# A change to a kernel

A Trainium2 kernel in raw Bass. Each change is traced through the code before it is run; then its result is given, and at the end why.

## The inputs

From the reference program:

~~~python
D_MODEL = 1024
BATCH = 1
SEQ = 512
DEPTH = 1
HEAD_DIM = 64
RWKV_WIDTH = D_MODEL // 2
RWKV_HEADS = RWKV_WIDTH // HEAD_DIM
DECAY_LORA = 64
ICLR_LORA = 64
RWKV_GN_EPS = 64e-5
NSA_WIDTH = D_MODEL // 4
NSA_HEADS = NSA_WIDTH // HEAD_DIM
N_BRANCH = 3
CMP_BLOCK = 32
CMP_STRIDE = 16
SEL_BLOCK = 64
SEL_TOPK = 16
WINDOW = 512
MEM_LEN = 256
MEM_WIDTH = D_MODEL // 4
MEM_HEADS = 4
MEM_HEAD_DIM = MEM_WIDTH // MEM_HEADS
MIX_WIDTH = RWKV_WIDTH + NSA_WIDTH + MEM_WIDTH
ROPE_THETA = 500000.0
ROPE_DIM = HEAD_DIM // 4
Q_BLOCK = 128
NORM_EPS = 1e-6
NEG_INF = -1e30
FORCE_SCORE = 1e4
RWKV_SIZES = (RWKV_WIDTH, RWKV_WIDTH, RWKV_WIDTH, RWKV_WIDTH, DECAY_LORA, ICLR_LORA)
NSA_SIZES = (NSA_WIDTH, NSA_WIDTH, NSA_HEADS * N_BRANCH) + (HEAD_DIM,) * 6
MEM_SIZES = (MEM_WIDTH, MEM_WIDTH)
RWKV_COLS = sum(RWKV_SIZES)
NSA_COLS = sum(NSA_SIZES)
MEM_COLS = sum(MEM_SIZES)
IN_COLS = RWKV_COLS + NSA_COLS + MEM_COLS
DEPTH_2 = 2
CHUNK = 64
QBLOCK = 128
EPS = 1e-6
SB_DH = 64
def setup_inputs(seed=0):
    out = dict(first_inputs(seed))
    for name, value in second_inputs(seed + 1).items():
        if name != "x":
            out[name + "_2"] = value
    return out
def setup_inputs(seed=0):
    import zlib
    import numpy as np
    out = dict(_drawn_inputs(seed))
    spreads = {}
    factors = {'rwkv_w_up': 8.0,
     'rwkv_k_k': 3.803,
     'rwkv_ln_w': 3.191,
     'rwkv_ln_b': 6.769,
     'nsa_gate_b': 4.463,
     'nsa_out_g': 2.962,
     'mem_out_g': 2.835,
     'ev_norm_2': 3.02,
     'diff_lq1_2': 8.0,
     'diff_subln_2': 5.265,
     'mla_g_cq_2': 8.0,
     'mla_g_ckv_2': 8.0,
     'od_norm_2': 6.231,
     'xa_norm_2': 8.0,
     'xa_mem_norm_2': 8.0,
     'final_norm_2': 2.845}
    for name, (base, spread) in spreads.items():
        noise = np.random.default_rng([zlib.crc32(name.encode()), seed]).standard_normal(out[name].shape)
        drawn = base * np.exp(spread * noise) if base else spread * noise
        out[name] = jnp.asarray(drawn.astype(out[name].dtype))
    for name, factor in factors.items():
        out[name] = (out[name] * factor).astype(out[name].dtype)
    return out
~~~

## The kernel

This version passes the check below. Parts that the changes do not touch are left out, as marked.

~~~python
from contextlib import ExitStack
import concourse.bass as bass
from concourse import mybir
F32 = mybir.dt.float32
F32R = mybir.dt.float32r
ALU = mybir.AluOpType
ACT = mybir.ActivationFunctionType
AX = mybir.AxisListType.X
P = 128
MARKS = []
T = 512
ND = 8
DECAY_C = 0.6065306597126334
# ... lines 14 to 30 left out
    at, out = 0, {}
# ... lines 32 to 35 left out
POFF, PN = offsets(PCOLS)
COFF, CN = offsets(CCOLS)
class Estimate:
    def __init__(self):
        self.at, self.last, self.dma, self.record, self.replay, self.picks = {}, 0.0, 0.0, False, False, []
    def run(self, eng, toks, cost):
        start = max([eng.free] + [self.at.get((id(s), v), 0.0) + 0.35 for s, v in toks])
        eng.free = start + cost
        self.last = max(self.last, eng.free)
        return eng.free
class Meter:
    def __init__(self, fixed, each):
        self.fixed, self.each = fixed, each
# ... lines 49 to 53 left out
    def activation(self, out, in_, func, bias=0.0, scale=1.0, accum_out=None):
        return self.size(out) + (0.2 if accum_out is not None else 0.0)
    def tensor_tensor(self, out, in0, in1, op):
        return self.size(out)
    def scalar_tensor_tensor(self, out, in0, scalar, in1, op0, op1):
        return self.size(out)
# ... lines 60 to 71 left out
class Engine:
    def __init__(self, eng, sem, link, est, cost):
        self.eng, self.sem, self.link = eng, sem, link
        self.est, self.cost, self.free = est, cost, 0.0
        self.count, self.seen = 0, {}
        self.n = 0
    def wait(self, *toks):
        need = {}
        def walk(t):
# ... lines 81 to 86 left out
            if t[0] is self.sem and not self.link:
# ... lines 88 to 90 left out
        for key, (sem, value) in need.items():
            if self.seen.get(key, 0) < value:
                self.seen[key] = value
                if self.eng is not None:
                    self.eng.wait_ge(sem, value)
        return list(need.values())
    def op(self, fn, *toks):
        if self.link and self.count:
            self.wait((self.sem, self.count))
        need = self.wait(*toks)
        self.count += 1
        self.est.at[(id(self.sem), self.count)] = self.est.run(self, need, fn(self.cost))
        if self.eng is not None:
# ... lines 104 to 117 stand in the diff
        self.ap, self.free, self.kind = ap, [], "own"
    def __getitem__(self, key):
        return self.ap[key]
class Pool:
    def __init__(self, aps):
        self.items = [Buf(a) for a in aps]
        self.low = len(aps)
    def get(self):
        assert self.items, "no free buffer"
        b = self.items.pop(0)
        self.low = min(self.low, len(self.items))
        return b
# ... lines 130 to 135 stand in the diff
def schedule(est, pe, pools, profiles, jobs):
    jobs = list(jobs)
# ... lines 138 to 160 left out
        held, peak, _ = profiles[job.key][job.at]
# ... lines 162 to 164 left out
        held, _, stage = rows[chosen.at]
# ... lines 166 to 198 left out
        est.last = 0.0
# ... lines 200 to 207 left out
def drive(gen):
    for _ in gen:
        pass
def plan(env, order):
    est = env.est
    S, V, A, G, PE = env.S, env.V, env.A, env.G, env.PE
# ... lines 214 to 221 stand in the diff
    def run(*jobs):
        schedule(est, PE, [pool, psum, stats], env.profiles, jobs)
    def shared(bufs, n):
        left, toks = [n], []
# ... lines 226 to 232 left out
    def C(name):
        o, n = COFF[name]
        return cst[:, o:o + n]
    def PV(name, i=0, n=1):
        o, _ = POFF[name]
        return pv[:, o + i:o + i + n]
    dcount = {}
    def load(dst, src, key, *toks):
        sem = sems[key]
        need = S.wait(*toks)
        dcount[key] = dcount.get(key, 0) + 16
        start = max([est.dma] + [est.at.get((id(s_), v), 0.0) for s_, v in need])
        est.dma = start + dst.free_size() * dst.shape[0] * 4 / 330e3
        est.at[(id(sem), dcount[key])] = est.dma + 2.0
# ... lines 247 to 253 stand in the diff
        e.wait(c_ok)
    seen, ready = [], {}
    for n, ra in enumerate(raw.items):
        ra.idx = n
    def convert(n):
# ... lines 259 to 261 left out
        hi, lo = w.ap[:, 0:1024], w.ap[:, 1024:2048]
        t1 = A.op(lambda e: e.activation(hi, ra[:, :], ACT.Copy), t, w.free)
        t2 = V.op(lambda e: e.tensor_tensor(lo, ra[:, :], hi.bitcast(F32), ALU.subtract), t1)
        raw.put(ra, t1, t2)
        ready[n] = (w, [t1, t2])
    def weight(name, u):
        n = len(seen)
        seen.append((name, u))
        if order is None:
            w, ra = wr.items[0], raw.items[0]
            A.op(lambda e: e.activation(w.ap[:, 0:1024], ra[:, :], ACT.Copy))
            V.op(lambda e: e.tensor_tensor(w.ap[:, 0:1024], ra[:, :], ra[:, :], ALU.subtract))
            return w, []
        assert order[n] == (name, u)
        for m in range(n, min(n + env.look, len(order))):
            if m not in ready and m not in done_units:
                convert(m)
        done_units.add(n)
        return ready.pop(n)
    done_units = set()
    def drop(w, *toks):
        if order is not None:
            wr.put(w, *toks)
# ... lines 285 to 288 left out
    def mm(out, lhsT, rhs, start, stop):
        def f(e):
            return e.matmul(out, lhsT, rhs, start=start, stop=stop, skip_group_check=True)
        n = 1
        for x in rhs.shape[1:]:
            n *= x
        f.cost = max(max(n, 32) / 2400 * (1 if rhs.dtype == F32R else 4), lhsT.shape[1] / 1200) + 0.003
        return f
    def tr(out, in_):
        def f(e):
            n = in_.shape[0]
# ... lines 300 to 312 stand in the diff
        return fns
    def split_scaled(src, scale, hi, lo, *toks):
        t1 = A.op(lambda e: e.activation(hi, src, ACT.Copy, scale=scale), *toks)
        t2 = V.op(lambda e: e.scalar_tensor_tensor(out=lo, in0=src, scalar=scale, in1=hi.bitcast(F32),
                                                   op0=ALU.mult, op1=ALU.subtract), t1)
        return t1, t2
    def split_plain(src, hi, lo, *toks):
        t1 = A.op(lambda e: e.activation(hi, src, ACT.Copy), *toks)
        t2 = V.op(lambda e: e.tensor_tensor(lo, src, hi.bitcast(F32), ALU.subtract), t1)
        return t1, t2
    def rsqrt(dst, src, scale, bias, *toks):
        log_table()
        t = A.op(lambda e: e.activation(dst, src, ACT.Ln, bias=bias, scale=scale), *toks)
        t2 = A.op(lambda e: e.activation(dst, dst, ACT.Exp, scale=-0.5))
        return t, t2
# ... lines 328 to 335 left out
    def silu(dst, src, tmp, *toks):
        t1 = tanh(tmp, src, *toks, scale=0.5)
        t2 = V.op(lambda e: e.tensor_scalar(tmp, tmp, 1.0, 0.5, ALU.add, ALU.mult), t1)
# ... lines 339 to 398 stand in the diff
        for step in range(6):
            i = step - 2
            if i >= 0:
                pt, t = pts.pop(i)
                fns = []
# ... lines 404 to 408 left out
                last = PE.many(fns, t, tv, [o[0].free for o in outs])
# ... lines 410 to 441 left out
    def turn(pr, nk, t):
        b = psum.get()
        tt = PE.many([tr(b[:, j:j + 128], pr[:, j:j + 128]) for j in range(0, nk, 128)], t, b.free)
        pool.put(pr, tt)
        pt = pool.get()
# ... lines 447 to 550 stand in the diff
        t2 = V.op(lambda e: e.tensor_tensor(dst, b[0:mw, :], nm.R[0:mw, :], ALU.mult), t, nm.tR, dst_free)
        psum.put(b, t2)
        return t2
    def proj_tm(nm, name, u, dst, dst_free, m=128):
        tmp = pool.get()
# ... lines 556 to 566 left out
    def block_norm(y, ty, gcol, dst, extra_mul=None, free=None):
        sq = pool.get()
# ... lines 569 to 571 left out
        t1, t2 = rsqrt(sq[:, :], b[:, :], 1.0 / 64, PV("eps6"), t)
# ... lines 573 to 577 left out
    Y = [None] * ND
# ... lines 579 to 590 left out
        tk = shifted(5 + i, 4 + i, k_[:, :], k_.free)
# ... lines 592 to 595 left out
        t1 = tanh(sg[:, :], b[:, :], t, t_omm, sg.free, bias=w0h[:, i:i + 1], scale=0.5)
# ... lines 597 to 602 left out
        t1 = tanh(a_[:, :], b[:, :], ta, a_.free, bias=a0h[:, i:i + 1], scale=0.5)
# ... lines 604 to 609 left out
            t = V.op(lambda e, cs=cs: e.tensor_tensor_scan(S_[:, cs], C("ones"), sg[:, cs], 0.0, ALU.mult, ALU.add),
                     S_.free, t)
# ... lines 612 to 621 left out
        t1 = A.op(lambda e: e.activation(Sx[:, :], Sx[:, :], ACT.Exp, scale=-DECAY_C), t)
        t2 = A.op(lambda e: e.activation(E2[:, :], S_[:, :], ACT.Exp, scale=DECAY_C))
        t3 = A.op(lambda e: e.activation(S_[:, :], S_[:, :], ACT.Exp, scale=-DECAY_C))
# ... lines 625 to 628 left out
        tmp = pool.get()
# ... lines 630 to 647 left out
        def KR(c, which=None):
# ... lines 649 to 670 left out
        tv = shifted(9 + i, 8 + i, v_[:, :], v_.free)
        yield
        toks = []
        vt, kt, bt = pool.get(), pool.get(), pool.get()
        for src, dst, sc, ts in ((v_, vt, 1.0, tv), (k_, kt, 1.0, kh), (a_, bt, -1.0, tbh)):
# ... lines 676 to 758 left out
        for _ in range(2):
            next(ahead)
            yield
        other = inverse(1)
# ... lines 763 to 830 left out
        tmp = pool.get()
# ... lines 832 to 841 left out
        t1, t2 = rsqrt(tmp[:, :], b[:, :], 1.0 / 64, PV("gneps"), t)
# ... lines 843 to 848 left out
        Y[i] = (yt, t)
# ... lines 850 to 855 left out
        t1 = V.op(lambda e: e.tensor_tensor(dst, src, cos, ALU.mult), tsrc, tcs, dfree)
        tmp = pool.get()
        t2 = V.op(lambda e: e.tensor_tensor(tmp[:, :], b[:, :], sin, ALU.mult), t, tmp.free)
        psum.put(b, t2)
        t3 = V.op(lambda e: e.tensor_tensor(dst, dst, tmp[:, :], ALU.add))
# ... lines 861 to 871 left out
        w1 = [pool.get() for _ in range(4)]
        for n in range(4):
            load(w1[n][:, :], dram["cmp_w1"][:, n * T:n * T + T], "w1", w1[n].free)
        w2 = pool.get()
# ... lines 876 to 902 left out
        t1 = V.op(lambda e: e.tensor_copy(kc[:, 0:31], b[:, 0:31]), t, kc.free)
# ... lines 904 to 923 left out
        tv = proj_tm(nm, "w_in", 26, vsw[:, :], vsw.free)
# ... lines 925 to 937 left out
        fns = []
# ... lines 939 to 1015 left out
        t1 = PE.many([mm(b[:, :], C(rot), k_[:, :], True, True)], t, b.free)
        t2 = V.op(lambda e: e.tensor_tensor(k_[:, :], k_[:, :], cos[:, :], ALU.mult), t1, tcs)
        tmp = pool.get()
        t2 = V.op(lambda e: e.tensor_tensor(tmp[:, :], b[:, :], sin[:, :], ALU.mult), tmp.free)
        psum.put(b, t2)
        t3 = V.op(lambda e: e.tensor_tensor(k_[:, :], k_[:, :], tmp[:, :], ALU.add))
# ... lines 1022 to 1025 left out
        tq = proj_fm(nm, "w_in", (21, 22)[z], q[:, :], q.free)
        yield
        ob = psum.get()
# ... lines 1029 to 1038 left out
        to = V.op(lambda e: e.tensor_copy(o[:, :], ob[:, :]), t, o.free)
        psum.put(ob, to)
        gt, tmp = pool.get(), pool.get()
# ... lines 1042 to 1051 left out
    t_omm = V.op(lambda e: e.tensor_scalar(a0h, PV("a0h", 0, 4), 0.5, None, ALU.mult))
    MARKS.clear()
# ... lines 1054 to 1064 stand in the diff
    sh = Norm()
    sh.m512, lm2, sh.lora = pool.get(), [pool.get(), pool.get()], pool.get()
# ... lines 1067 to 1069 left out
    sh.lm = lambda l: lm2[l // 4][:, (l % 4) * 128:(l % 4) * 128 + 128]
    sh.wdad = pool.get()
# ... lines 1072 to 1078 stand in the diff
    t = V.op(lambda e: e.tensor_scalar(sh.wdad[:, :], rt[:, :], omm[:, 16:17], None, ALU.mult), sh.wdad.free)
    t = V.op(lambda e: e.scalar_tensor_tensor(out=sh.wdad[:, 1:T], in0=rt[:, 0:T - 1], scalar=PV("mu", 16),
# ... lines 1081 to 1085 left out
    done = shared([(pool, x) for x in mk.kts + mk.vts], 2)
    run(*[Job(f"rwkv{i}", rwkv_pair(nm, i, sh), i) for i in range(4)], Job("nsa", nsa(nm), -2),
# ... lines 1088 to 1121 stand in the diff
        yield
        tk = proj_fm(nm, "ev_w_in", 4 + h, k[:, :], k.free)
        yield
        v3 = r3(v.ap, 4)
        tv = proj_tm(nm, "ev_w_in", 8 + h, v[:, :], v.free)
        yield
        slope = 2.0 ** (-8.0 * (h + 1) / 4)
        both, pts = {}, {}
        ob = psum.get()
# ... lines 1131 to 1175 left out
        o_, sq = pool.get(), pool.get()
        to = V.op(lambda e: e.tensor_copy(o_[:, :], ob[:, :]), t, o_.free)
# ... lines 1178 to 1182 left out
        t1, t2 = rsqrt(sq[:, :], b[:, :], 1.0 / 128, PV("eps6"), t)
# ... lines 1184 to 1187 left out
        Y[h] = (o_, t)
        yield
    def mla(nm, sd):
        cos, sin = pool.get(), pool.get()
        tcs = [load(cos[:, :], dram["mla_cos"], "mcs", cos.free), load(sin[:, :], dram["mla_sin"], "mcs", sin.free)]
        kr = pool.get()
# ... lines 1194 to 1226 stand in the diff
        yield
        qn, qrp = [pool.get() for _ in range(4)], [pool.get(), pool.get()]
        qt = []
        wq, wqt = None, None
        for mtl in range(6):
            if mtl % 4 == 0:
                if wq is not None:
                    drop(wq, t)
                wq, wqt = weight("uq", mtl // 4)
# ... lines 1236 to 1251 left out
        for h in range(4):
# ... lines 1253 to 1263 left out
            t3 = PE.many([tr(b[:, tt * 128:tt * 128 + 128], tmp[:, tt * 128:tt * 128 + 128]) for tt in range(4)],
                         t2, b.free)
            pool.put(tmp, t3)
            t2 = A.op(lambda e, b=b, h=h: e.activation(vn[h][:, :], b[:, :], ACT.Copy), t3, vn[h].free)
            psum.put(b, t2)
# ... lines 1269 to 1275 stand in the diff
        def head(h):
            hp = slice((h % 2) * 64, (h % 2) * 64 + 64)
            v3 = r3(vn[h].ap, 4)
            ob = psum.get()
            t = yield from attn_head(
                lambda i: ([(qn[h][:, i * 128:i * 128 + 128], kn[h][:, 0:(i + 1) * 128]),
                            (qrp[h // 2][hp, i * 128:i * 128 + 128], kr[hp, 0:(i + 1) * 128])],
                           [qt, kt_, tkr]),
                [128, 256, 384, 512], SC, [(ob, 0, lambda j: v3[:, j, :])], vt_, diag=(sd.cm[:, 0:128], sd.td))
            o_ = qn[h]
            t2 = A.op(lambda e: e.activation(o_[:, :], ob[:, :], ACT.Copy), t)
            psum.put(ob, t2)
            Y[4 + h] = (o_, t2)
            pool.put(kn[h], t)
            pool.put(vn[h], t)
# ... lines 1291 to 1297 stand in the diff
            w_ = min(512, 1280 - n * 512)
            t = load(dt[n][:, 0:w_], dram["dist"][:, n * 512:n * 512 + w_], "cs", dt[n].free)
        dmb = pool.get()
        t = load(dmb[:, 0:128], dram["cmask"], "cs", dmb.free)
        sd.td = t
# ... lines 1303 to 1310 left out
        sd.dist = dist
        sd.cm = dmb
        ls = stats.get()
# ... lines 1314 to 1320 left out
        lambda_init = 0.8 - 0.6
        t = V.op(lambda e: e.tensor_scalar(ls[:, 4:5], ls[:, 4:5], lambda_init, None, ALU.subtract))
# ... lines 1323 to 1413 stand in the diff
            tq = V.op(lambda e: e.tensor_scalar(q[:, :], q[:, :], 0.125, None, ALU.mult))
            yield
            tk = proj_fm(nm, "sb_w_in", 8 + z, k[:, :], k.free)
            yield
            v3 = r3(v.ap, 4)
            tv = proj_tm(nm, "sb_w_in", 16 + z, v[:, :], v.free)
            yield
            y = pool.get()
            ob = psum.get()
# ... lines 1423 to 1474 left out
            Y[z] = (y, t2)
            for x in (q, k, v):
# ... lines 1477 to 1500 stand in the diff
    return seen, pool
class Env:
    pass
def build(nc, dram):
    with ExitStack() as ctx:
        def sb(name, cols, dt=F32):
            return ctx.enter_context(nc.sbuf_tensor(name, [P, cols], dt))
        env = Env()
        env.dram = dram
        env.look, env.profiles = 2, {}
        env.psum = [ctx.enter_context(nc.psum_tensor(f"ps{i}", [P, 512], F32))[:, :] for i in range(8)]
        env.cst, env.pv = sb("cst", CN), sb("pv", PN)
        env.omm = sb("omm", 32)
# ... lines 1514 to 1535 stand in the diff
            def engine(name, eng, link, cost):
                return Engine(eng if real else None, es[name], link, env.est, cost)
# ... lines 1538 to 1541 left out
        env.est.record = True
        plan(env, None)
        engines(False)
        order, _ = plan(env, None)
        picks = env.est.picks
        engines(True)
        env.est.replay, env.est.picks = True, picks
# ... lines 1549 to 1596 left out
def _units(w, cols=None):
# ... lines 1598 to 1628 left out
        w2 = x["mlp_w2_2"][n]
# ... lines 1630 to 1633 left out
    tiles = np.concatenate([nope, rope, np.zeros((2, 128, 2, 128), f)])
# ... lines 1635 to 1667 left out
def kernel(**inputs):
# ... lines 1669 to 1673 left out
    dram = {}
    for name, a in arrays.items():
        dram[name] = nc.dram_tensor("d_" + name, a.shape, mybir.dt.from_np(a.dtype), kind="ExternalInput").ap()
    dram["outT"] = nc.dram_tensor("d_outT", (8, 128, T), F32, kind="ExternalOutput").ap()
# ... lines 1678 to 1681 left out
~~~

## The check

Each version is built for the chip and then run in the instruction-level simulator with its race detector on. The run must end, and the outputs must be finite and agree with the reference within bounds. A version can fail by a data race, a semaphore race, a deadlock, NaN or inf, wrong values, a read of memory that it has not written, or a refusal by the build. The simulator fills memory that was never written with NaN and refuses most reads of bytes that still belong to an earlier tile.

## Change 1, to the kernel above

~~~diff
--- before.py
+++ after.py
@@ -104,14 +104,21 @@
             fn(self.eng).then_inc(self.sem, 1)
         return (self.sem, self.count)
     def many(self, fns, *toks):
-        need = self.wait(*toks)
+        need, cost = self.wait(*toks), 0.0
+        for fn in fns:
+            if isinstance(fn, list):
+                if cost:
+                    self.est.run(self, need, cost)
+                need, cost = self.wait(fn), 0.0
+                continue
+            cost += fn.cost
+            if self.eng is not None:
+                self.n += 1
+                ins = fn(self.eng)
         self.count += 1
-        self.est.at[(id(self.sem), self.count)] = self.est.run(self, need, sum(f.cost for f in fns))
+        self.est.at[(id(self.sem), self.count)] = self.est.run(self, need, cost)
         if self.eng is not None:
-            self.n += len(fns)
-            for fn in fns[:-1]:
-                fn(self.eng)
-            fns[-1](self.eng).then_inc(self.sem, 1)
+            ins.then_inc(self.sem, 1)
         return (self.sem, self.count)
 class Buf:
     def __init__(self, ap):
@@ -130,6 +137,30 @@
     def put(self, b, *toks):
         b.free = list(toks)
         self.items.append(b)
+class Region:
+    def __init__(self, pairs, plain, name):
+        self.hi, self.lo = [Buf(a) for a in pairs[:8]], [Buf(a) for a in pairs[8:]]
+        self.items = [Buf(a) for a in plain]
+        for n, b in enumerate(self.items):
+            b.kind, b.pair = name, n % 8
+        self.name = name
+    def lend(self, pool, keep=()):
+        toks = [b.free for b in self.hi + self.lo]
+        for b in self.items:
+            if b.pair not in keep:
+                b.free = list(toks)
+                pool.items.append(b)
+        self.items = [b for b in self.items if b.pair in keep]
+    def take(self, pool):
+        mine = [b for b in pool.items if b.kind == self.name]
+        pool.items = [b for b in pool.items if b.kind != self.name]
+        toks = [b.free for b in mine] + [b.free for b in self.hi + self.lo]
+        self.items = self.items + mine
+        assert len(self.items) == 16
+        for b in self.hi + self.lo:
+            b.free = list(toks)
+    def toks(self):
+        return [[a.tok, b.tok] for a, b in zip(self.hi, self.lo)]
 class Job:
     def __init__(self, key, gen, rank=0):
         self.key, self.gen, self.rank, self.ready, self.turn, self.at = key, gen, rank, 0.0, 0, 0
@@ -214,8 +245,7 @@
     dram, sems = env.dram, env.sems
     psum, pool = Pool(env.psum), Pool(env.tiles)
     raw, wr = Pool(env.raw), Pool(env.wr)
-    ahi, alo = [Buf(a) for a in env.ahi], [Buf(a) for a in env.alo]
-    hhi, hlo = [Buf(a) for a in env.hhi], [Buf(a) for a in env.hlo]
+    act, other = [Region(a, f, n) for n, (a, f) in enumerate(env.regions)]
     X = [Buf(a) for a in env.x]
     stats = Pool(env.stats)
     cst, pv = env.cst, env.pv
@@ -247,7 +277,15 @@
         if S.eng is not None:
             S.eng.dma_start(dst, src).then_inc(sem, 16)
         return (sem, dcount[key])
+    def mem_load(src):
+        bufs = [pool.get() for _ in range(4)]
+        tiles = []
+        for i in range(ND):
+            ap = bufs[i // 2].ap[:, (i % 2) * 256:(i % 2) * 256 + 256]
+            tiles.append((ap, load(ap, dram[src][i], f"mem{i % 4}", bufs[i // 2].free)))
+        return bufs, tiles
     c_ok = [load(cst[:, :], dram["cst"], "cst"), load(pv[:, :], dram["pvec"], "cst")][-1]
+    mem0 = mem_load("memT")
     for i in range(ND):
         X[i].tok = load(X[i][:, :], dram["xT"][i], f"x{i}")
     for e in (V, A, PE, G):
@@ -300,13 +338,15 @@
             return e.transpose(out, in_, C("ident")[0:n, 0:n])
         f.cost = 0.06
         return f
-    def fm(bank, w, hi, lo, nk, start=True, stop=True, m=(0, 128), n=(0, T), wk=0, row=0):
+    def fm(bank, w, hi, lo, nk, start=True, stop=True, m=(0, 128), n=(0, T), wk=0, row=0, toks=None):
         fns = []
         mw = m[1] - m[0]
         out = bank[row:row + mw, 0:n[1] - n[0]]
         for k in range(nk):
             a_hi, a_lo = hi[k][:, n[0]:n[1]], lo[k][:, n[0]:n[1]]
             s = start and k == 0
+            if toks is not None:
+                fns.append([toks[k]])
             e_ = stop and k == nk - 1
             fns += [mm(out, whi(w, wk + k, *m), a_hi, s, False), mm(out, whi(w, wk + k, *m), a_lo, False, False),
                     mm(out, wlo(w, wk + k, *m), a_hi, False, e_)]
@@ -339,60 +379,57 @@
         return V.op(lambda e: e.tensor_tensor(dst, tmp, src, ALU.mult), t2)
     class Norm:
         pass
-    def squares(tiles, n, acc):
-        tmp = pool.get()
-        t = None
-        for i, (ap, tok) in enumerate(tiles):
-            dst = acc if i == 0 else tmp.ap[:, 0:n]
-            ts = A.op(lambda e, dst=dst, ap=ap: e.activation(dst, ap, ACT.Square), tok, t,
-                      acc_free if i == 0 else tmp.free)
-            if i:
-                t = V.op(lambda e: e.tensor_tensor(acc, acc, tmp.ap[:, 0:n], ALU.add), ts)
-            else:
-                t = ts
-        pool.put(tmp, t)
-        return t
-    acc_free = None
-    def stats_of(acc, n, t_acc, d, eps="eps6"):
-        R = pool.get()
-        b = psum.get()
-        t = PE.many([mm(b[:, 0:n], C("ones"), acc, True, True)], t_acc, b.free)
-        t1, tR = rsqrt(R[:, 0:n], b[:, 0:n], 1.0 / d, PV(eps), t, R.free)
-        psum.put(b, t1)
-        out = Norm()
-        out.R, out.tR = R, tR
-        out.t_acc_read = t
-        return out
-    def norm_input(gname):
-        acc = pool.get()
-        nonlocal acc_free
-        acc_free = acc.free
-        for i in range(ND):
-            t1, t2 = split_scaled(X[i][:, :], PV(gname, i), ahi[i][:, :], alo[i][:, :], X[i].tok, ahi[i].free,
-                                  alo[i].free)
-            ahi[i].tok, alo[i].tok = t1, t2
-        t = squares([(X[i][:, :], X[i].tok) for i in range(ND)], T, acc.ap)
-        nm = stats_of(acc.ap, T, t, 1024)
-        pool.put(acc, nm.t_acc_read)
-        nm.act = [[a.tok for a in ahi], [a.tok for a in alo]]
-        for i in range(ND):
-            X[i].reads = [ahi[i].tok, alo[i].tok, t]
-        return nm
-    def residual_dense(name, hi, lo, act_toks):
-        last = None
+    class Squares:
+        def __init__(self, n=T):
+            self.buf, self.n, self.t = pool.get(), n, None
+        def add(self, ap, tok):
+            acc = self.buf[:, 0:self.n]
+            if self.t is None:
+                self.t = A.op(lambda e: e.activation(acc, ap, ACT.Square), tok, self.buf.free)
+                return self.t
+            tmp = pool.get()
+            t = A.op(lambda e: e.activation(tmp[:, 0:self.n], ap, ACT.Square), tok, tmp.free)
+            self.t = V.op(lambda e: e.tensor_tensor(acc, acc, tmp[:, 0:self.n], ALU.add), t, self.t)
+            pool.put(tmp, self.t)
+            return t
+        def stats(self, d, eps="eps6"):
+            n = self.n
+            R = pool.get()
+            b = psum.get()
+            t = PE.many([mm(b[:, 0:n], C("ones"), self.buf[:, 0:n], True, True)], self.t, b.free)
+            pool.put(self.buf, t)
+            t1, tR = rsqrt(R[:, 0:n], b[:, 0:n], 1.0 / d, PV(eps), t, R.free)
+            psum.put(b, t1)
+            out = Norm()
+            out.R, out.tR = R, tR
+            return out
+    class InputNorm:
+        def __init__(self, gname, r):
+            self.g, self.r, self.sq = gname, r, Squares()
+        def add(self, i):
+            x, h, l = X[i], self.r.hi[i], self.r.lo[i]
+            h.tok, l.tok = split_scaled(x[:, :], PV(self.g, i), h[:, :], l[:, :], x.tok, h.free, l.free)
+            t = self.sq.add(x[:, :], x.tok)
+            x.reads = [h.tok, l.tok, t]
+        def end(self):
+            nm = self.sq.stats(1024)
+            nm.r = self.r
+            nm.act = self.r.toks()
+            return nm
+    def residual_dense(name, src, u0=0, after=None):
         for u in range(ND):
-            w, wt = weight(name, u)
+            w, wt = weight(name, u0 + u)
             b = psum.get()
-            t = PE.many(fm(b, w, hi, lo, ND), wt, act_toks, b.free)
+            t = PE.many(fm(b, w, src.hi, src.lo, ND, toks=src.toks()), wt, b.free)
             drop(w, t)
-            t2 = V.op(lambda e, u=u, b=b: e.tensor_tensor(X[u][:, :], X[u][:, :], b[:, :], ALU.add), t,
-                      X[u].tok, X[u].reads)
+            t2 = V.op(lambda e: e.tensor_tensor(X[u][:, :], X[u][:, :], b[:, :], ALU.add), t, X[u].tok, X[u].reads)
             psum.put(b, t2)
             X[u].tok = t2
-            last = t
-            yield
-        for a in hi + lo:
-            a.free = [last]
+            X[u].reads = None
+            if after is not None:
+                after(u)
+        for a in src.hi + src.lo:
+            a.free = [t]
     def attn_head(score, nks, scale, outs, tv, diag=None, gate=None, first=True):
         prs, pts = {}, {}
         last = None
@@ -447,104 +484,71 @@
         t = A.op(lambda e: e.activation(pt[:, 0:nk], b[:, 0:nk], ACT.Copy), tt, pt.free)
         psum.put(b, t)
         return pt, t
-    mem_w = [("w_mem_kv", u) for u in range(4)]
-    def mem_act(src, gname, m_hi, m_lo):
-        tiles = []
-        bufs = [pool.get() for _ in range(4)]
-        acc = pool.get()
-        nonlocal acc_free
-        acc_free = acc.free
-        for i in range(ND):
-            bf = bufs[i // 2]
-            ap = bf.ap[:, (i % 2) * 256:(i % 2) * 256 + 256]
-            t = load(ap, dram[src][i], "mem", bf.free)
-            tiles.append((ap, t))
+    def mem_act(loaded, gname, r):
+        bufs, tiles = loaded
+        mp = Norm()
+        sl = lambda b, i: Buf(b[i // 2].ap[:, (i % 2) * 256:(i % 2) * 256 + 256])
+        mp.hi, mp.lo, mp.r = [sl(r.hi, i) for i in range(ND)], [sl(r.lo, i) for i in range(ND)], r
+        mp.sq = Squares(256)
+        mp.act = []
         for i, (ap, t) in enumerate(tiles):
-            t = tiles[-1][1]
-            t1, t2 = split_scaled(ap, PV(gname, i), m_hi[i][:, :], m_lo[i][:, :], t, m_hi[i].free, m_lo[i].free)
-            m_hi[i].tok, m_lo[i].tok = t1, t2
-        t = squares([(ap, tiles[-1][1]) for ap, _ in tiles], 256, acc.ap[:, 0:256])
-        nm = stats_of(acc.ap[:, 0:256], 256, t, 1024)
-        pool.put(acc, nm.t_acc_read)
-        for bf in bufs:
-            pool.put(bf, t, m_hi[7].tok, m_lo[7].tok)
-        nm.act = [[a.tok for a in m_hi], [a.tok for a in m_lo]]
-        return nm
-    extra = Pool(env.extra)
-    def to_pool(keep=()):
-        toks = [b.free for b in hhi + hlo]
-        kept = [b for b in extra.items if b.pair in keep]
-        for b in extra.items:
-            if b.pair not in keep:
-                b.free = list(toks)
-                pool.items.append(b)
-        extra.items = kept
-    def to_pairs():
-        mine = [b for b in pool.items if b.kind == "pair"]
-        pool.items = [b for b in pool.items if b.kind != "pair"]
-        toks = [b.free for b in mine] + [b.free for b in hhi + hlo]
-        extra.items = extra.items + mine
-        assert len(extra.items) == 16
-        for b in hhi + hlo:
-            b.free = list(toks)
-    for n, b in enumerate(extra.items):
-        b.kind, b.pair = "pair", n % 8
-    def mem_pairs():
-        m_hi = [Buf(hhi[i // 2].ap[:, (i % 2) * 256:(i % 2) * 256 + 256]) for i in range(ND)]
-        m_lo = [Buf(hlo[i // 2].ap[:, (i % 2) * 256:(i % 2) * 256 + 256]) for i in range(ND)]
-        for i in range(ND):
-            m_hi[i].free, m_lo[i].free = hhi[i // 2].free, hlo[i // 2].free
-        return m_hi, m_lo
-    def mem_kv(nm, name, nh_tiles, m_hi, m_lo):
-        kts = [pool.get() for _ in range(nh_tiles // 2)]
-        vts = [pool.get() for _ in range(nh_tiles // 2)]
-        n = nh_tiles
-        kap = [kts[i // 2].ap[:, (i % 2) * 256:(i % 2) * 256 + 256] for i in range(n)]
-        nv = n // 4 if n >= 4 else 1
+            ts = split_scaled(ap, PV(gname, i), mp.hi[i][:, :], mp.lo[i][:, :], t, r.hi[i // 2].free,
+                              r.lo[i // 2].free)
+            mp.act.append(list(ts))
+            t2 = mp.sq.add(ap, t)
+            if i % 2:
+                pool.put(bufs[i // 2], list(ts), t2)
+        return mp
+    def mem_kv(mp, name, n):
+        nm = Norm()
+        nm.kts = [pool.get() for _ in range(n // 2)]
+        nm.vts = [pool.get() for _ in range(n // 2)]
+        nm.kap = [nm.kts[i // 2].ap[:, (i % 2) * 256:(i % 2) * 256 + 256] for i in range(n)]
+        mp.out = nm
         def vap(mt, c0, c1):
             if n == 2:
-                return vts[0].ap[:, mt * 256 + c0:mt * 256 + c1]
+                return nm.vts[0].ap[:, mt * 256 + c0:mt * 256 + c1]
             h = c0 // 512
-            return vts[mt * 2 + h].ap[:, c0 - 512 * h:c1 - 512 * h]
-        tk, tv = [], []
-        t = None
-        for u in range(n):
-            w, wt = weight(name, u)
-            b = psum.get()
-            t = PE.many(fm(b, w, m_hi, m_lo, ND, n=(0, 256)), wt, nm.act, b.free)
-            drop(w, t)
-            t2 = V.op(lambda e, u=u, b=b: e.tensor_tensor(kap[u], b[:, 0:256], nm.R[:, 0:256], ALU.mult), t, nm.tR,
-                      kts[u // 2].free)
-            psum.put(b, t2)
-            tk.append(t2)
-            yield
-        for u in range(n):
-            w, wt = weight(name, n + u)
-            b = psum.get()
-            t = PE.many(fm(b, w, m_hi, m_lo, ND, n=(0, 256)), wt, nm.act, b.free)
-            drop(w, t)
-            tmp = pool.get()
-            t2 = V.op(lambda e: e.tensor_tensor(tmp[:, 0:256], b[:, 0:256], nm.R[:, 0:256], ALU.mult), t, nm.tR,
-                      tmp.free)
-            psum.put(b, t2)
-            b = psum.get()
-            t3 = PE.many([tr(b[:, mt * 128:mt * 128 + 128], tmp[:, mt * 128:mt * 128 + 128]) for mt in range(2)], t2,
-                         b.free)
-            pool.put(tmp, t3)
-            for mt in range(2):
-                t2 = A.op(lambda e: e.activation(vap(mt, u * 128, u * 128 + 128), b[:, mt * 128:mt * 128 + 128],
-                                                 ACT.Copy), t3, [x.free for x in vts])
-            psum.put(b, t2)
-            tv.append(t2)
-            yield
-        pool.put(nm.R, (V.sem, V.count))
-        for b_ in hhi + hlo:
+            return nm.vts[mt * 2 + h].ap[:, c0 - 512 * h:c1 - 512 * h]
+        nm.vap = vap
+        nm.tk, nm.tv = [None] * n, [None] * n
+        rs = mp.sq.stats(1024)
+        for a in range(0, n, 2):
+            for u in (a, a + 1):
+                w, wt = weight(name, u)
+                b = psum.get()
+                t = PE.many(fm(b, w, mp.hi, mp.lo, ND, n=(0, 256), toks=mp.act), wt, b.free)
+                drop(w, t)
+                nm.tk[u] = V.op(lambda e: e.tensor_tensor(nm.kap[u], b[:, 0:256], rs.R[:, 0:256], ALU.mult), t, rs.tR,
+                                nm.kts[u // 2].free)
+                psum.put(b, nm.tk[u])
+                yield
+            for u in (a, a + 1):
+                w, wt = weight(name, n + u)
+                b = psum.get()
+                t = PE.many(fm(b, w, mp.hi, mp.lo, ND, n=(0, 256)), wt, b.free)
+                drop(w, t)
+                tmp = pool.get()
+                t2 = V.op(lambda e: e.tensor_tensor(tmp[:, 0:256], b[:, 0:256], rs.R[:, 0:256], ALU.mult), t, rs.tR,
+                          tmp.free)
+                psum.put(b, t2)
+                yield
+                b = psum.get()
+                t3 = PE.many([tr(b[:, mt * 128:mt * 128 + 128], tmp[:, mt * 128:mt * 128 + 128]) for mt in range(2)],
+                             t2, b.free)
+                pool.put(tmp, t3)
+                for mt in range(2):
+                    t2 = A.op(lambda e: e.activation(vap(mt, u * 128, u * 128 + 128), b[:, mt * 128:mt * 128 + 128],
+                                                     ACT.Copy), t3, [x.free for x in nm.vts])
+                psum.put(b, t2)
+                nm.tv[u] = t2
+        pool.put(rs.R, (V.sem, V.count))
+        for b_ in mp.r.hi + mp.r.lo:
             b_.free = [t]
-        nm.kts, nm.vts, nm.kap, nm.vap, nm.tk, nm.tv = kts, vts, kap, vap, tk, tv
     def proj_fm(nm, name, u, dst, dst_free, scale=None, row0=0, m=(0, 128)):
         w, wt = weight(name, u)
         b = psum.get()
-        t = PE.many(fm(b, w, ahi, alo, ND, m=m), wt, nm.act, b.free)
+        t = PE.many(fm(b, w, nm.r.hi, nm.r.lo, ND, m=m, toks=nm.act), wt, b.free)
         drop(w, t)
         nm.last = t
         mw = m[1] - m[0]
@@ -1054,11 +1058,15 @@
     def mark(s):
         MARKS.append((s, PE.n)); print("est", s, PE.free, V.free, A.free)
     mark("mem")
-    m_hi, m_lo = mem_pairs()
-    mk = mem_act("memT", "mem_norm_g", m_hi, m_lo)
-    nm = norm_input("norm_in_g")
-    drive(mem_kv(mk, "w_mem_kv", 2, m_hi, m_lo))
-    to_pool()
+    mp = mem_act(mem0, "mem_norm_g", other)
+    nb = InputNorm("norm_in_g", act)
+    for i, _ in enumerate(mem_kv(mp, "w_mem_kv", 2)):
+        for n in (2 * i, 2 * i + 1):
+            if n < ND:
+                nb.add(n)
+    mk = mp.out
+    nm = nb.end()
+    other.lend(pool)
     for x_ in X:
         x_.free = [x_.tok, x_.reads]
         pool.items.append(x_)
@@ -1072,7 +1080,7 @@
     rt = pool.get()
     w_, wt_ = weight("w_in", 29)
     b = psum.get()
-    t = PE.many(fm(b, w_, ahi, alo, ND), wt_, nm.act, b.free)
+    t = PE.many(fm(b, w_, act.hi, act.lo, ND, toks=nm.act), wt_, b.free)
     drop(w_, t)
     t = V.op(lambda e, b=b: e.tensor_tensor(rt[:, :], b[:, :], nm.R[:, :], ALU.mult), t, nm.tR, rt.free)
     psum.put(b, t)
@@ -1088,34 +1096,46 @@
         *[Job(f"mem{z}", mem_head(nm, mk, z, done), 5) for z in range(2)])
     for x in (sh.m512, lm2[0], lm2[1], sh.lora, sh.wdad):
         pool.put(x, Y[3][1], (PE.sem, PE.count), (G.sem, G.count))
-    def finish_mix(nm, name):
+    def split_outputs(nm):
         pool.put(nm.R, (V.sem, V.count))
+        r = nm.r
         for i in range(ND):
             yb, ty = Y[i]
-            t1, t2 = split_plain(yb[:, :], ahi[i][:, :], alo[i][:, :], ty, nm.last)
+            t1, t2 = split_plain(yb[:, :], r.hi[i][:, :], r.lo[i][:, :], ty, nm.last)
             pool.put(yb, t1, t2)
-            ahi[i].tok, alo[i].tok = t1, t2
-        drive(residual_dense(name, ahi, alo, [[a.tok for a in ahi], [a.tok for a in alo]]))
+            r.hi[i].tok, r.lo[i].tok = t1, t2
+    def finish_mix(nm, name, gname):
+        nonlocal act, other
+        split_outputs(nm)
+        other.take(pool)
+        nb = InputNorm(gname, other)
+        residual_dense(name, act, after=nb.add)
+        act, other = other, act
+        return nb.end()
     mark("wout")
-    X = [b for b in pool.items if b.kind != "pair"][:ND]
+    X = [b for b in pool.items if b.kind == "own"][:ND]
     assert len(X) == ND
     pool.items = [b for b in pool.items if b not in X]
     for i in range(ND):
         X[i].tok, X[i].reads = load(X[i][:, :], dram["xT"][i], f"x{i}", X[i].free), None
-    finish_mix(nm, "w_out")
-    def final_norm(gname):
-        acc = pool.get()
-        nonlocal acc_free
-        acc_free = acc.free
-        t = squares([(X[i][:, :], X[i].tok) for i in range(ND)], T, acc.ap)
-        nm = stats_of(acc.ap, T, t, 1024)
-        pool.put(acc, nm.t_acc_read)
-        for i in range(ND):
-            X[i].tok = V.op(lambda e, i=i: e.scalar_tensor_tensor(
-                out=X[i][:, :], in0=X[i][:, :], scalar=PV(gname, i), in1=nm.R[:, :], op0=ALU.mult, op1=ALU.mult),
-                nm.tR, X[i].tok, t)
-        pool.put(nm.R, X[7].tok)
-    final_norm("norm_final_g")
+    split_outputs(nm)
+    other.take(pool)
+    sq = Squares()
+    def square(u):
+        X[u].reads = sq.add(X[u][:, :], X[u].tok)
+    residual_dense("w_out", act, after=square)
+    fin = sq.stats(1024)
+    act, other = other, act
+    def scale_out(fin, gname, i):
+        X[i].tok = V.op(lambda e: e.scalar_tensor_tensor(
+            out=X[i][:, :], in0=X[i][:, :], scalar=PV(gname, i), in1=fin.R[:, :], op0=ALU.mult, op1=ALU.mult),
+            fin.tR, X[i].tok, X[i].reads)
+    nb = InputNorm("ev_norm", act)
+    for i in range(ND):
+        scale_out(fin, "norm_final_g", i)
+        nb.add(i)
+    nm = nb.end()
+    pool.put(fin.R, X[7].tok)
     def diff_head(nm, h, sd):
         q, k, v = pool.get(), pool.get(), pool.get()
         tq = proj_fm(nm, "ev_w_in", h, q[:, :], q.free)
@@ -1194,33 +1214,26 @@
         t = proj_fm(nm, "ev_w_in", 15, kr[:, :], kr.free)
         tkr = roped_inplace(kr, t, "rot_m", cos, sin, tcs)
         yield
-        ws = sd.lowrank
         toks = []
         def low(units, gname, dsts, d):
             cs = [pool.get() for _ in units]
             ts = []
             for c_, u in zip(cs, units):
                 ts.append(proj_fm(nm, "ev_w_in", u, c_[:, :], c_.free))
-            acc = pool.get()
-            sq = pool.get()
-            t = A.op(lambda e: e.activation(acc[:, :], cs[0][:, :], ACT.Square), ts[0], acc.free)
-            if len(cs) > 1:
-                t = A.op(lambda e: e.activation(sq[:, :], cs[1][:, :], ACT.Square), ts[1], sq.free)
-                t = V.op(lambda e: e.tensor_tensor(acc[:, :], acc[:, :], sq[:, :], ALU.add), t)
-            pool.put(sq, t)
-            s_ = stats_of(acc.ap, T, t, d)
-            pool.put(acc, s_.t_acc_read)
+            sq = Squares()
+            rd = [sq.add(c_[:, :], t) for c_, t in zip(cs, ts)]
+            s_ = sq.stats(d)
             res = []
             for n, c_ in enumerate(cs):
                 t = V.op(lambda e, n=n, c_=c_: e.scalar_tensor_tensor(
                     out=c_[:, :], in0=c_[:, :], scalar=PV(gname, n), in1=s_.R[:, :], op0=ALU.mult, op1=ALU.mult),
-                    s_.tR)
+                    s_.tR, rd)
                 t1, t2 = split_plain(c_[:, :], dsts[n][0][:, :], dsts[n][1][:, :], t, dsts[n][0].free)
                 pool.put(c_, t1, t2)
                 res += [t1, t2]
             pool.put(s_.R, t)
             return res
-        hq, hk = [(hhi[0], hlo[0]), (hhi[1], hlo[1])], [(hhi[2], hlo[2])]
+        hq, hk = [(other.hi[n], other.lo[n]) for n in range(2)], [(other.hi[2], other.lo[2])]
         tq_ = low([12, 13], "g_cq", hq, 256)
         yield
         tkv_ = low([14], "g_ckv", hk, 128)
@@ -1269,7 +1282,7 @@
             vt_.append(t2)
             yield
         drop(wk_, t)
-        for b_ in hhi + hlo:
+        for b_ in other.hi + other.lo:
             b_.free = [t]
         SC = 192.0 ** -0.5
         done = shared([(pool, x) for x in qrp + [kr]], 4)
@@ -1291,7 +1304,6 @@
             done(t)
         yield [Job(f"mla{h}", head(h), h + 1) for h in range(4)]
     def even_layer():
-        nm = norm_input("ev_norm")
         sd = Norm()
         dt = [pool.get() for _ in range(3)]
         for n in range(3):
@@ -1323,91 +1335,80 @@
         sd.nlam = ls[:, 4:5]
         sd.sub = ls[:, 5:6]
         sd.tlam = V.op(lambda e: e.tensor_scalar(ls[:, 5:6], PV("subln"), 1.0 - lambda_init, None, ALU.mult))
-        sd.lowrank = None
-        return nm, sd, dt + [dmb], ls
+        return sd, dt + [dmb], ls
     mark("even")
-    to_pairs()
-    to_pool((0, 1, 2))
-    nm, sd, dts, ls = even_layer()
+    other.lend(pool, (0, 1, 2))
+    sd, dts, ls = even_layer()
     run(Job("mla", mla(nm, sd), -1), *[Job(f"diff{h}", diff_head(nm, h, sd), h) for h in range(4)])
     for x in dts:
         pool.put(x, Y[3][1], (V.sem, V.count))
     stats.put(ls, (V.sem, V.count))
     mark("ewout")
-    finish_mix(nm, "ev_w_out")
-    to_pairs()
-    def cross(n):
-        m_hi, m_lo = mem_pairs()
-        mk = mem_act("mem2T", f"xa_mem{n}", m_hi, m_lo)
-        nm = norm_input(f"xa_norm{n}")
-        drive(mem_kv(mk, f"wkv{n}", 8, m_hi, m_lo))
-        to_pool()
+    mem2 = mem_load("mem2T")
+    nm = finish_mix(nm, "ev_w_out", "xa_norm0")
+    def cross(n, nm, mem2):
+        nonlocal act, other
+        mp = mem_act(mem2, f"xa_mem{n}", other)
+        other.lend(pool, (0, 1, 2, 3))
+        qs = {}
+        def queries(h):
+            q = [pool.get(), pool.get()]
+            qs[h] = q, [proj_fm(nm, f"wq{n}", 2 * h + z, q[z][:, :], q[z].free) for z in range(2)]
         def head(h):
-            q = [pool.get(), pool.get()]
-            tq = []
-            for z in range(2):
-                tq.append(proj_fm(nm, f"wq{n}", 2 * h + z, q[z][:, :], q[z].free))
+            if h not in qs:
+                queries(h)
                 yield
+            q, tq = qs[h]
+            mk = mp.out
             obs = [psum.get(), psum.get()]
             cols = [(2 * h + z) * 128 for z in range(2)]
+            ts = [mk.tk[2 * h:2 * h + 2], mk.tv[2 * h:2 * h + 2]]
             t = yield from attn_head(
-                lambda i: ([(q[z][:, i * 128:i * 128 + 128], mk.kap[2 * h + z]) for z in range(2)], [tq, mk.tk]),
+                lambda i: ([(q[z][:, i * 128:i * 128 + 128], mk.kap[2 * h + z]) for z in range(2)], [tq, ts[0]]),
                 [256] * 4, 1.0 / 16,
-                [(ob, 0, lambda j, c0=c0: mk.vap(j, c0, c0 + 128)) for ob, c0 in zip(obs, cols)], mk.tv)
+                [(ob, 0, lambda j, c0=c0: mk.vap(j, c0, c0 + 128)) for ob, c0 in zip(obs, cols)], ts[1])
             for z, ob in enumerate(obs):
                 t2 = A.op(lambda e: e.activation(q[z][:, :], ob[:, :], ACT.Copy), t)
                 psum.put(ob, t2)
                 Y[2 * h + z] = (q[z], t2)
-        run(*[Job(f"cross{h}", head(h), h) for h in range(4)])
+        def keys():
+            queries(0)
+            yield
+            queries(1)
+            yield
+            for i, _ in enumerate(mem_kv(mp, f"wkv{n}", 8)):
+                yield [Job(f"cross{i // 4 - 1}", head(i // 4 - 1), 2)] if i % 4 == 0 and i else None
+            yield [Job("cross3", head(3), 2)]
+        run(Job("keys", keys(), 1))
+        mk = mp.out
         for x in mk.kts + mk.vts:
             pool.put(x, (PE.sem, PE.count))
-        pool.put(nm.R, (V.sem, V.count))
-        for i in range(ND):
-            yb, ty = Y[i]
-            t1, t2 = split_plain(yb[:, :], ahi[i][:, :], alo[i][:, :], ty, nm.last)
-            pool.put(yb, t1, t2)
-            ahi[i].tok, alo[i].tok = t1, t2
-        drive(residual_dense(f"wo{n}", ahi, alo, [[a.tok for a in ahi], [a.tok for a in alo]]))
-        to_pairs()
-    def mlp(n):
-        nm = norm_input(f"mlp_norm{n}")
+        other.lend(pool)
+        return finish_mix(nm, f"wo{n}", f"mlp_norm{n}")
+    def mlp(n, nm, nb):
         for qd in range(4):
-            ht = []
             for u in range(ND):
                 w, wt = weight(f"w1{n}", qd * 8 + u)
                 b = psum.get()
-                t = PE.many(fm(b, w, ahi, alo, ND), wt, nm.act, b.free)
+                t = PE.many(fm(b, w, act.hi, act.lo, ND, toks=nm.act), wt, b.free)
                 drop(w, t)
                 tmp = pool.get()
-                t1 = V.op(lambda e, b=b, tmp=tmp: e.scalar_tensor_tensor(
+                t1 = V.op(lambda e: e.scalar_tensor_tensor(
                     out=tmp[:, :], in0=b[:, :], scalar=0.0, in1=nm.R[:, :], op0=ALU.max, op1=ALU.mult), t, nm.tR,
                     tmp.free)
                 psum.put(b, t1)
-                t2 = A.op(lambda e, tmp=tmp: e.activation(tmp[:, :], tmp[:, :], ACT.Square), t1)
-                t3, t4 = split_plain(tmp[:, :], hhi[u][:, :], hlo[u][:, :], t2, hhi[u].free, hlo[u].free)
-                pool.put(tmp, t3, t4)
-                ht += [t3, t4]
-            for a in ahi + alo:
+                t2 = A.op(lambda e: e.activation(tmp[:, :], tmp[:, :], ACT.Square), t1)
+                h, l = other.hi[u], other.lo[u]
+                h.tok, l.tok = split_plain(tmp[:, :], h[:, :], l[:, :], t2, h.free, l.free)
+                pool.put(tmp, h.tok, l.tok)
+            for a in act.hi + act.lo:
                 a.free = [t]
-            drive(residual_dense_q(f"w2{n}", qd, ht))
+            if qd < 3:
+                residual_dense(f"w2{n}", other, qd * 8)
         pool.put(nm.R, (V.sem, V.count))
-    def residual_dense_q(name, qd, ht):
-        last = None
-        for u in range(ND):
-            w, wt = weight(name, qd * 8 + u)
-            b = psum.get()
-            t = PE.many(fm(b, w, hhi, hlo, ND), wt, ht, b.free)
-            drop(w, t)
-            t2 = V.op(lambda e, u=u, b=b: e.tensor_tensor(X[u][:, :], X[u][:, :], b[:, :], ALU.add), t,
-                      X[u].tok, X[u].reads)
-            psum.put(b, t2)
-            X[u].tok = t2
-            last = t
-            yield
-        for a in hhi + hlo:
-            a.free = [last]
-    def sb_layer():
-        nm = norm_input("od_norm")
+        add = nb()
+        residual_dense(f"w2{n}", other, 24, add)
+    def sb_layer(nm):
         def pair(z):
             q, k, v = pool.get(), pool.get(), pool.get()
             tq = proj_fm(nm, "sb_w_in", z, q[:, :], q.free)
@@ -1477,24 +1478,33 @@
                 pool.put(x, t)
             yield
         run(*[Job(f"sb{z}", pair(z), z) for z in range(8)])
-        return nm
     mark("cross(0)")
-    cross(0)
+    nm = cross(0, nm, mem2)
     mark("mlp(0)")
-    mlp(0)
-    to_pool()
-    mark("nm = sb_layer()")
-    nm = sb_layer()
-    mark("finish_mix(nm, sb_w_out)")
-    finish_mix(nm, "sb_w_out")
-    to_pairs()
+    nb = []
+    def next_norm():
+        nb.append(InputNorm("od_norm", act))
+        return nb[0].add
+    mlp(0, nm, next_norm)
+    nm = nb[0].end()
+    other.lend(pool)
+    mark("sb")
+    sb_layer(nm)
+    mark("sbout")
+    mem2 = mem_load("mem2T")
+    nm = finish_mix(nm, "sb_w_out", "xa_norm1")
     mark("cross(1)")
-    cross(1)
+    nm = cross(1, nm, mem2)
     mark("mlp(1)")
-    mlp(1)
-    mark("final_norm(final_norm)")
-    final_norm("final_norm")
+    def last_squares():
+        nonlocal sq
+        sq = Squares()
+        return square
+    mlp(1, nm, last_squares)
+    mark("final")
+    fin = sq.stats(1024)
     for i in range(ND):
+        scale_out(fin, "final_norm", i)
         t = load(dram["outT"][i], X[i][:, :], "out", X[i].tok)
     S.wait(t)
     print("least free", pool.low, psum.low)
@@ -1514,22 +1524,20 @@
         env.x = [sb(f"X{i}", T)[:, :] for i in range(ND)]
         env.raw = [sb(f"raw{i}", 1024)[:, :] for i in range(4)]
         env.wr = [sb(f"wr{i}", 2048, F32R)[:, :] for i in range(3)]
-        env.ahi = [sb(f"ahi{i}", T, F32R)[:, :] for i in range(ND)]
-        env.alo = [sb(f"alo{i}", T, F32R)[:, :] for i in range(ND)]
         env.stats = [sb(f"st{i}", 66)[:, :] for i in range(16)]
-        env.hhi, env.hlo, env.extra = [], [], []
         start = nc.sbuf_base
-        fence = sb("fence", 16 * T)
+        fence = sb("fence", 32 * T)
         at = fence_address(start)
-        for i in range(16):
-            d = env.hhi if i < 8 else env.hlo
-            d.append(nc.alloc_sbuf_tensor_at(f"h{i}", [P, T], F32R, offset=at + i * T * 4)[:, :])
-            env.extra.append(nc.alloc_sbuf_tensor_at(f"e{i}", [P, T], F32, offset=at + i * T * 4)[:, :])
+        env.regions = []
+        for r in range(2):
+            both = [[nc.alloc_sbuf_tensor_at(f"{k}{r}_{i}", [P, T], dt, offset=at + (r * 16 + i) * T * 4)[:, :]
+                     for i in range(16)] for k, dt in (("pair", F32R), ("plain", F32))]
+            env.regions.append(both)
         n = (nc.sbuf_top - nc.sbuf_base - 64) // (T * 4)
         env.tiles = [sb(f"t{i}", T)[:, :] for i in range(n)]
         sem = lambda name: ctx.enter_context(nc.semaphore(name))
         env.sems = {k: sem("s_" + k) for k in
-                    ["cst", "mem", "cs", "ncs", "mcs", "cmask", "w1", "rm", "out"] + [f"x{i}" for i in range(8)] + [f"raw{i}" for i in range(4)]}
+                    ["cst", "cs", "ncs", "mcs", "cmask", "w1", "rm", "out"] + [f"x{i}" for i in range(8)] + [f"raw{i}" for i in range(4)] + [f"mem{i}" for i in range(4)]}
         es = {k: sem("s_" + k) for k in ("V", "A", "G", "PE", "S")}
         def engines(real):
             env.est = Estimate()
~~~

### Trace

1. The hunks in order.
 - `many`: a list inside `fns` becomes a mid-stream wait. One increment on the last instruction remains.
 - `Region`: two sets of 16 hi/lo tiles, aliased by 16 plain tiles; `lend`, `take`, `toks`.
 - `mem_load`: 4 pool buffers, 8 DMAs on semaphores `f"mem{i % 4}"`; issued before the X loads.
 - `fm` gains `toks`. `Squares`, `InputNorm` and a new `residual_dense` replace `squares`, `stats_of`, `norm_input`.
 - `mem_act` and `mem_kv` rewritten; per-tile tokens.
 - `proj_fm`, the top level, `finish_mix`, final scale, `low` in mla, `cross`, `mlp` and the tail use the regions.
 - `build`: `ahi`/`alo` dropped, fence grows to 32 tiles, semaphore `mem` becomes `mem0` to `mem3`.

2. `many`. With `toks` given, `fns` is [wait0], mm, mm, mm, [wait1], and so on. The first element is a list with `cost` 0.0, so no estimate runs. `ins` ends as the last matmul, because the last element of each `fm` is a matmul. `ins.then_inc` covers the group. The Trainium skill's TensorE page says matmuls start and complete in program order, so one increment on the last is sound. Could the mid-stream wait stall a cycle? PE waits for A and V splits of tile k, and those wait on loads and on earlier A, V and PE work, none on the group being issued. Closed.

3. Region layout. `at + (r * 16 + i) * T * 4` runs r=0, i=0 at 0 up to r=1, i=15 at 31 tiles; the fence is `32 * T` columns, so the last byte is the fence's last. Space: the old version had 16 tiles of `ahi`/`alo` plus 16 of fence; the new has 32. The sum is unchanged. `both` is [pair list, plain list], and `for n, (a, f)` feeds them as pairs and plain. Names `pair0_3`, `plain1_7` are distinct.

4. Region lifetime. At start `other` holds the mem halves in hi/lo 0 to 3. `mem_kv` ends with `b_.free = [t]` for all 16, t being the last projection matmul; earlier readers precede it on PE. `lend` hands plain tiles those tokens. In `take`, tokens of returned plain tiles and of the pairs become each pair's `free`. Partial lends: mla keeps pairs 0, 1, 2 and uses `other.hi[0..2]`; cross keeps 0 to 3, and `hi[i // 2]` for i=7 is 3. `b.pair = n % 8` keeps both the hi and lo aliases. Closed.

5. X reuse. In `residual_dense` V writes `X[u]` after `X[u].tok` and `X[u].reads`, then sets reads to None, then `after(u)` sets the new ones. `scale_out` waits `X[i].reads`, the Square's token from A, and `nb.add(i)` then waits the new tok. `lo` in `split_scaled` carries no own free token on V, but t1 is an A instruction that waited on `h.free, l.free`, and V waits t1. Closed.

6. `split_outputs` writes `r.hi[i]` after `nm.last`, the last projection matmul issued; the matmuls that read the region are on PE at or before it, and they waited for the splits, in which V reads `hi`. In `mlp`, `act.hi` frees are set to the latest group before `InputNorm("od_norm", act)` writes them, since `add = nb()` follows the fourth quarter's loop. Closed.

7. `Squares.add`, i=0: A writes acc and returns its token. i=1: A writes tmp, V adds with waits on t and `self.t`. The first writer is A, `self.t` orders V behind it. `stats` reads acc on PE after the last `self.t`. Closed.

8. `mem_load` counts. For i=0: semaphore mem0, `dcount` 16, token (mem0, 16). i=1, 2, 3: mem1, mem2, mem3 at 16. i=4: mem0 again, token (mem0, 32); i=7: (mem3, 32). The loads go out on S with `need = S.wait(*toks)`, where toks is `bufs[i // 2].free`, empty at the first call. So S issues DMA 0 and DMA 4 with no wait between them, and both increments are outstanding on mem0.

9. Who waits on 16? In the removed `mem_act`, the line `t = tiles[-1][1]` replaced each tile's token by the last, the total count of the single semaphore, which only all the DMAs complete can reach. The new loop is `for i, (ap, t) in enumerate(tiles):` and `split_scaled(ap, ..., t, ...)`. For i=0 A therefore does `wait_ge(mem0, 16)` while DMA 4, also adding 16 to mem0, may be in flight.

10. Is that wait closed by something else? The engine wait on `c_ok` covers only "cst". Nothing on A waits for (mem0, 32) before tile 0's activation; that value first appears at i=4. Could queue order on S settle it? The Trainium skill's DMA page says no: each of up to 16 engines adds its share independently, completion is not FIFO per issuing engine, and two DMAs in flight sharing one semaphore let the wait for the first pass on the second's early increments. So (mem0, 16) can be met by different increments.

11. Do other shared semaphores have the same shape? "mcs" has two loads but `tcs` holds both tokens and the second dominates; "cst" keeps `[-1]`; `raw` and `x{i}` stand one per buffer; "out" is waited at its last count only. The intermediate wait is new here.

12. The second trip repeats it. `mem_load("mem2T")` gives mem0 48 for i=0 and 64 for i=4, again with only buffer frees between, and `mem_act(mem2, ...)` waits 48 for tile 0. The third call uses 80 and 96. Tiles 1, 2, 3 have the same form on mem1 to mem3.

13. `cross` and the schedule. `keys` yields a job list at i=4, 8, 12 for heads 0, 1, 2, then head 3 at the end; by i=4 `mem_kv` has passed the transposes of units 0 and 1, so `mk.tk[0:2]` and `mk.tv[0:2]` are set. Pool sufficiency rests on the scheduler, whose lines are partly left out; nothing printed shows exhaustion.

14. Weighing. The region rewrite and the mid-group waits close on printed lines. The intermediate waits on mem0 to mem3 are met first, in the opening stage and on every schedule: a wait for 16 that DMA 0 and DMA 4 can both feed. Values may well come out right when transfers finish in order, yet the race detector should report the semaphore. The forecast is a semaphore race in the first `mem_act`.

Verdict before the run: it fails with a semaphore race (chance of passing: 14 in 100).

### Result

The version failed with a semaphore race.

~~~text
SemaphoreRace: Activation (I-141) waits for semaphore $120 s_mem0 >= 16, which can be met by SP (I-115) (incremented it to 16) and also by SP (I-119) (incremented it to 32): on hardware the wait may pass after either.
~~~

## Trying a fix

Steps 8 to 10 found this fault. s_mem0 carries tile 0 (SP I-115, to 16) and tile 4 (SP I-119, to 32), unordered on S, while Activation I-141 waits for 16. Each of the eight tiles needs its own semaphore; waiting for the total instead would discard the per-tile tokens.

~~~diff
--- before.py
+++ after.py
@@ -283,5 +283,5 @@
         for i in range(ND):
             ap = bufs[i // 2].ap[:, (i % 2) * 256:(i % 2) * 256 + 256]
-            tiles.append((ap, load(ap, dram[src][i], f"mem{i % 4}", bufs[i // 2].free)))
+            tiles.append((ap, load(ap, dram[src][i], f"mem{i}", bufs[i // 2].free)))
         return bufs, tiles
     c_ok = [load(cst[:, :], dram["cst"], "cst"), load(pv[:, :], dram["pvec"], "cst")][-1]
@@ -1538,5 +1538,5 @@
         sem = lambda name: ctx.enter_context(nc.semaphore(name))
         env.sems = {k: sem("s_" + k) for k in
-                    ["cst", "cs", "ncs", "mcs", "cmask", "w1", "rm", "out"] + [f"x{i}" for i in range(8)] + [f"raw{i}" for i in range(4)] + [f"mem{i}" for i in range(4)]}
+                    ["cst", "cs", "ncs", "mcs", "cmask", "w1", "rm", "out"] + [f"x{i}" for i in range(8)] + [f"raw{i}" for i in range(4)] + [f"mem{i}" for i in range(8)]}
         es = {k: sem("s_" + k) for k in ("V", "A", "G", "PE", "S")}
         def engines(real):
~~~

Within one call of mem_load each semaphore now has one DMA, so its count names one tile. Later calls raise it to 32 and 48; buffer frees from much later work should order those increments after the earlier waits. Four more semaphores should fit, and buffers and schedule stay as they were. The main risk is a second fault beyond I-141 in the regions, the mid-group waits or cross, though their printed tokens close. Chance of passing: 76 in 100.

The patched version passed the check.

The run confirms that the eight mem semaphores remove the reported race and that no second fault shows in the check; the patched version was not run on a chip. The patch cures the fault: within a call each count belongs to one load. It costs four more semaphores and keeps the per-tile waits and every part of the change. That later calls' increments are ordered by buffer frees rests partly on left-out lines, but the race detector accepted it.

## Why change 1 failed

The rule is in the Trainium skill's DMA page: the engines add their shares independently, so two in-flight DMAs on one semaphore can fill the first one's count. The page reports stale partitions from this on trn2, so the fault could give wrong values on a chip; it was not run on one here. Before the change, `t = tiles[-1][1]` made the consumers wait for the total, which all eight loads must reach.

The trace in hindsight. The trace's forecast was right. Steps 8 to 10 decided it, and they hold.

Some closings leaned on lines left out: step 3 on `fence_address`, step 11 on the loads of `raw` and on how `wait` merges two tokens, step 13 on the scheduler, as it says. The patched version, which differs only in semaphore names and number, settles for the check that the regions, mid-group waits and pool sizes hold. No second fault was named.

To carry over. When a wait for the last of several DMA loads becomes a wait per load, check that no other load in flight increments the same semaphore; while such loads are in flight together, a count short of their total does not say which load landed.
